# A change to a kernel

A Trainium2 kernel in raw Bass. Each change is traced through the code before it is run; then its result is given, and at the end why.

## The inputs

From the reference program:

~~~python
D_MODEL = 1024
BATCH = 1
SEQ = 512
DEPTH = 1
PLE_DIM = 256
D_FF = 2816
N_HEADS = 8
N_KV_HEADS = 2
HEAD_DIM = 64
HEADS_PER_GROUP = N_HEADS // N_KV_HEADS
NSA_WIDTH = N_HEADS * HEAD_DIM
KV_WIDTH = N_KV_HEADS * HEAD_DIM
S5_WIDTH = D_MODEL - NSA_WIDTH
S5_GROUP = 16
S5_GROUPS = S5_WIDTH // S5_GROUP
S5_STATE = 64
CMP_LEN = 32
CMP_STRIDE = 16
CMP_HIDDEN = 256
SEL_BLOCK = 64
SEL_TOPK = 16
WINDOW = 512
Q_BLOCK = 128
ROPE_THETA = 10000.0
RMS_EPS = 1e-6
NEG = -1e30
BIG = 1e9
IN_COLS = NSA_WIDTH + 6 * KV_WIDTH + 3 * N_HEADS + S5_WIDTH
DEPTH_2 = 2
D_RG = D_MODEL
RG_HEADS = 8
RG_HEAD_DIM = D_RG // RG_HEADS
D_ML = D_MODEL
ML_HEADS = 4
ML_HEAD_DIM = D_ML // ML_HEADS
D_MIX = D_RG + D_ML
D_IN = 2 * D_RG + 3 * D_ML
CONV_WIDTH = 4
RG_C = 8.0
ML_CHUNK = 128
EPS = 1e-6
_drawn_inputs = setup_inputs
def setup_inputs(seed=0):
    out = dict(first_inputs(seed))
    for name, value in second_inputs(seed + 1).items():
        if name != "x":
            out[name + "_2"] = value
    return out
def setup_inputs(seed=0):
    import zlib
    import numpy as np
    out = dict(_drawn_inputs(seed))
    spreads = {}
    factors = {'norm_ffn1': 2.755,
     'norm_mix': 3.773,
     'cmp_pe_k': 8.0,
     'cmp_pe_v': 3.057,
     's5_a_re': 64.0,
     's5_a_im': 2.874,
     's5_log_dt': 2.899,
     's5_b_re': 4.05,
     's5_b_im': 4.067,
     's5_c_re': 4.102,
     's5_c_im': 4.021,
     's5_b_glu': 8.0,
     'norm_ffn2': 3.112,
     'norm_ple': 6.803,
     'norm_g_2': 8.0,
     'rg_conv_b_2': 5.302,
     'rg_w_a_2': 2.871,
     'rg_b_a_2': 23.766,
     'rg_b_x_2': 8.0,
     'ml_conv_b_2': 8.0,
     'ml_w_if_2': 8.0,
     'ml_norm_g_2': 8.0,
     'final_g_2': 8.15}
    for name, (base, spread) in spreads.items():
        noise = np.random.default_rng([zlib.crc32(name.encode()), seed]).standard_normal(out[name].shape)
        drawn = base * np.exp(spread * noise) if base else spread * noise
        out[name] = jnp.asarray(drawn.astype(out[name].dtype))
    for name, factor in factors.items():
        out[name] = (out[name] * factor).astype(out[name].dtype)
    return out
~~~

## The kernel

This version passes the check below. Parts that the changes do not touch are left out, as marked.

~~~python
from contextlib import ExitStack
import numpy as np
import concourse.bass as bass
from concourse import mybir
ALU = mybir.AluOpType
ACT = mybir.ActivationFunctionType
F32 = mybir.dt.float32
F32R = mybir.dt.float32r
AXX = mybir.AxisListType.X
P = 128
T = 512
KD = 8
NEG = -1e30
EPS = 1e-6
VEC_COLS = [
    ("norm_ffn1", 8), ("norm_mix", 8), ("norm_ffn2", 8), ("norm_ple", 8), ("norm_final", 8),
    ("a_re", 16), ("a_im", 16), ("log_dt", 16), ("s5_d", 4), ("b_glu", 4), ("pe_k", 16), ("pe_v", 16),
# ... lines 18 to 26 left out
CONST_COLS = [("cos", T), ("sin", T), ("ident", P), ("ones", P), ("rot", P), ("causal", P),
              ("cneg", 128), ("c01", 128), ("sel_i", P), ("sel_f", P)]
# ... lines 29 to 31 left out
    CONST_AT[_name] = (_n, _w)
    _n += _w
NCONST = _n
def adas(half, i):
    if half == 0:
        return 2 if i >= 10 else 0
    return 0 if i > 10 else 3 if i < 8 else 2
def out2_order():
    return [(m, c) for c in range(2) for m in range(5)] + [(m, c) for m in range(5, 8) for c in range(2)]
def plan():
    out = []
    def ffn(z):
        for half in range(2):
            for mi in range(11):
                out.extend(("w13" + z, (half * 11 + mi) * 2 + x, 1024, True) for x in range(2))
# ... lines 47 to 54 stand in the diff
    out.extend(("w_pg", m, 1024, True) for m in range(8))
    for l in range(2):
        for part in (0, 2, 1):
            out.extend(("w_in2", 40 * l + 8 * part + m, 1024, True) for m in range(8))
        out.extend(("ml_wqk", 4 * l + c, 1024, False) for c in range(4))
        out.extend(("ml_wv", 2 * l + c, 1024, False) for c in range(2))
        out.extend(("ml_wvT", 2 * l + c, 1024, False) for c in range(2))
        out.extend(("w_in2", 40 * l + 8 * part + m, 1024, True) for part in (3, 4) for m in range(8))
        out.extend(("w_out2", 16 * l + 2 * m + c, 1024, True) for m, c in out2_order())
    return out
class Queue:
    def __init__(self, sem):
        self.sem, self.n, self.ops, self.seen = sem, 0, [], {}
    def wait(self, *tokens):
        for t in tokens:
            if t is None:
                continue
            if isinstance(t, list):
# ... lines 73 to 78 left out
    def __call__(self, fn, *tokens, sig=True):
        self.wait(*tokens)
        if sig:
# ... lines 82 to 87 left out
    def last(self):
        return (self.sem, self.n)
def program(nc, D, out):
    ctx = ExitStack()
    with ctx:
# ... lines 93 to 105 left out
        HNH, HNL = tiles_(sb("HNH", KD * T, F32R)), tiles_(sb("HNL", KD * T, F32R))
        HX = place("HX", at_hn, 2 * KD * T)
        TMPf = sb("TMP", 4 * T)
        TMP = tiles_(TMPf)
        SQf = sb("SQ", 2 * T)
        SQ = tiles_(SQf)
        ACC = sb("ACC", T)[:, :]
        RSf = sb("RS", 2 * T)
        RS, RR = RSf[:, 0:T], RSf[:, T:2 * T]
        CONST = sb("CONST", NCONST)
# ... lines 116 to 118 left out
        TOK = sb("TOK", 8)[:, :]
# ... lines 120 to 123 left out
        NSLOT, SLOT = 3, 1408
        RAW = sb("RAW", NSLOT * SLOT)
        NW = 3
        WHI, WLO = sb("WHI", NW * SLOT, F32R), sb("WLO", NW * SLOT, F32R)
# ... lines 128 to 130 left out
        PS = [ctx.enter_context(nc.psum_tensor(f"PS{b}", [P, T], F32)) for b in range(8)]
        def const(name):
            a, w = CONST_AT[name]
            return CONST[:, a:a + w]
        def vec(name, i=None, n=1):
            a, w = VEC_AT[name]
            return VEC[:, a:a + w] if i is None else VEC[:, a + i:a + i + n]
        COS, SIN, IDENT, ONES, ROT = (const(n) for n in ("cos", "sin", "ident", "ones", "rot"))
# ... lines 139 to 148 left out
        def fetch():
# ... lines 150 to 153 left out
            src = D[name] if i is None else D[name][i]
# ... lines 155 to 157 left out
            sp.ops.append(lambda e: e.dma_start(raw, src).then_inc(slot_sem[s], 16))
            tok = (slot_sem[s], 16 * (k // NSLOT + 1))
# ... lines 160 to 165 left out
            hi, lo = WHI[:, w * SLOT:w * SLOT + n], WLO[:, w * SLOT:w * SLOT + n]
            th = A(act, hi, raw, ACT.Copy, tok, w_free[w])
            tl = TT(dve, lo, raw, hi.bitcast(F32), ALU.subtract, th)
# ... lines 169 to 189 left out
        def chunk(name, i, shape):
            raw, s, tok = ask(name, i, False)
            return shaped(raw, shape), s, tok
# ... lines 193 to 195 left out
        def wchunk(name, i, k, m=P):
            hi, lo, w, th, tl = ask(name, i, True)
            return shaped(hi, (k, m)), shaped(lo, (k, m)), w, th, tl
        def wrelease(w, *tokens):
            w_free[w] = list(tokens)
            ahead()
        own = [0]
        def load(dst, src, q=sp, *tokens):
            s = sem(f"s_ld{own[0]}")
            own[0] += 1
            q.wait(*tokens)
            q.ops.append(lambda e: e.dma_start(dst, src).then_inc(s, 16))
            return (s, 16)
        banks = [(b, []) for b in range(7)]
        STAT = PS[7]
        def take():
            b, tokens = banks.pop(0)
            pe.wait(*tokens)
            return b
        def give(b, *tokens):
            banks.append((b, list(tokens)))
        def mm(o, l, r, start=True, stop=True, *tokens, sig=False):
            return pe(lambda e: e.matmul(o, l, r, start=start, stop=stop, skip_group_check=True), *tokens, sig=sig)
        def tr(o, i, ident, *tokens, sig=False):
            return pe(lambda e: e.transpose(o, i, ident), *tokens, sig=sig)
# ... lines 221 to 226 left out
        def dense3(o, w, xh, xl, xt, off=0, n=None, start=True, stop=True):
            hi, lo, _, th, tl = w
# ... lines 229 to 235 left out
        def A(q, o, i, f, *tokens, **kw):
            return q(lambda e: e.activation(o, i, f, **kw), *tokens)
        def TT(q, o, a, b, op, *tokens):
            return q(lambda e: e.tensor_tensor(o, a, b, op), *tokens)
        def TS(q, o, a, s1, s2, op0, op1, *tokens):
            if op1 is None:
                return q(lambda e: e.tensor_scalar(o, a, s1, None, op0), *tokens)
            return q(lambda e: e.tensor_scalar(o, a, s1, s2, op0, op1), *tokens)
        def STT(o, a, s, b, op0, op1, *tokens):
            return dve(lambda e: e.scalar_tensor_tensor(out=o, in0=a, scalar=s, in1=b, op0=op0, op1=op1), *tokens)
        def RECIP(o, i, *tokens):
            return dve(lambda e: e.reciprocal(o, i), *tokens)
        def bc(ap, axis, shape):
            return ap.unsqueeze(axis).to_broadcast(shape)
        M_, A_, S_ = ALU.mult, ALU.add, ALU.subtract
        def everyone():
            return [pe.last, act.last, dve.last, pool.last]
        def ar(at, *shape):
            n = int(np.prod(shape))
            assert at + n <= NAR, (at, shape)
            v = AR[:, at:at + n]
            if len(shape) == 2:
                v = v.rearrange("p (a b) -> p a b", b=shape[1])
            if len(shape) == 3:
                v = v.rearrange("p (a b c) -> p a b c", b=shape[1], c=shape[2])
            return v
        t_vec = load(VEC[:, :], D["vecs"])
        t_xs = [load(H[:, 2 * c:2 * c + 2, :], D["xT"][:, 2 * c:2 * c + 2, :], act) for c in range(4)]
        t_const = load(CONST[:, :], D["consts"], act)
# ... lines 265 to 269 left out
        def square(k, acc, tok, scale=1.0):
# ... lines 271 to 285 left out
        def rstd_fast(dst, tokens_, n, ready, free, x=None):
# ... lines 287 to 294 left out
            d2 = RECIP(s2, s1, a)
            for j in range(4):
                t2 = mm(PS[b][:, P * j:P * j + P], TOK[:, 4 + j:5 + j].to_broadcast([P, P]), IDENT, True, True, d2, sig=j == 3)
# ... lines 298 to 339 left out
        tmp_free = [[], [], [], []]
        HIDHk, HIDLk = [HIDH[:, k, :] for k in range(11)], [HIDL[:, k, :] for k in range(11)]
        def ffn(w13, w2, xt, post, pre=None, side=lambda half, i: None):
            hid_free = pre
            for half in range(2):
                hidt = []
                for mi in range(11):
                    bs = []
# ... lines 348 to 379 left out
                hid_free = t
# ... lines 381 to 385 left out
        CpR, CpI = ar(6144, 16, 32), ar(6656, 16, 32)
# ... lines 387 to 393 left out
        def s5_params():
            dt, x, th, k, r, cs, sn, t1, t2, arr, aii, br, bi, den = (sm(i) for i in range(14))
# ... lines 396 to 450 left out
            while d < P:
                sh = [P, 16, d]
# ... lines 453 to 455 left out
                cw, sw = c1_.to_broadcast(sh), s1_.to_broadcast(sh)
                for o, (x1, x2), op in ((TC, (cw, sw), S_), (TSN, (sw, cw), A_)):
# ... lines 458 to 461 left out
                yield
            s5_ready.append(t)
        def softplus_neg(dst, x):
            y, z, z2, acc, t1 = (LA[:, 16 * i:16 * i + 16] for i in range(5))
            t = A(act, y, x, ACT.Abs, t_vec, dve.last)
            t = A(act, y, y, ACT.Exp, t, scale=-1.0)
            t = TS(dve, z, y, 2.0, None, A_, None, t)
            t = RECIP(z, z, t)
            t = TT(dve, z, z, y, M_, t)
            t = TT(dve, z2, z, z, M_, t)
            t = TS(dve, acc, z2, 1.0 / 19, 1.0 / 17, M_, A_, t)
            for n in (15, 13, 11, 9, 7, 5, 3, 1):
                t = TT(dve, acc, acc, z2, M_, t)
                t = TS(dve, acc, acc, 1.0 / n, None, A_, None, t)
            t = TT(dve, acc, acc, z, M_, t)
            t = TS(dve, t1, x, -1.0, 0.0, M_, ALU.max, t)
            return STT(dst, acc, 2.0, t1, M_, A_, t)
# ... lines 479 to 483 left out
        s5_ready = []
        params = s5_params()
        ca_ready = []
        def side(half, i):
            if half == 0 and i < 10:
                next(params, None)
                next(params, None)
            if (half, i) == (0, 9):
                ada_start(s5_ready)
                t = softplus_neg(CA, vec("rg_lam"))
                ca_ready.append(TS(dve, CA, CA, -8.0, None, M_, None, t))
            for _ in range(adas(half, i)):
                ada()
        xt_mix = [None] * KD
# ... lines 498 to 504 stand in the diff
        GT, GX = ar(18432, 4, 24), ar(18528, 4, 24)
        CM, CS = ar(18624, 32), ar(18656, 32)
        HIDc = ar(18688, 2, 64)
        KCC = ar(18816, 64)
        VC = ar(18880, 128)
        ST4 = ar(19008, 7, 4)
# ... lines 511 to 523 stand in the diff
                w = wchunk("w_inA", c, 8)
                b = take()
                t = dense3(PS[b][:, :], w, HNHk, HNLk, xt_mix)
                wrelease(w[2], t)
                yield b, t, need_rs()
        tiles = w_in_tiles()
        ut = []
        for m in range(4):
            b, t, r = next(tiles)
            a = TT(dve, U[:, m, :], PS[b][:, :], RS, M_, t, r, t_pre)
            give(b, a)
            ut.append(a)
        b = take()
        for j in range(4):
            t = tr(PS[b][:, P * j:P * j + P], RS[:, P * j:P * j + P], IDENT, r, t_const, sig=j == 3)
        t_rt = A(act, RT, PS[b][:, :].rearrange("p (j x) -> p j x", j=4)[:, :, 0], ACT.Copy, t, t_pre)
        give(b, t_rt)
        ot = [None] * 8
# ... lines 542 to 548 stand in the diff
            def tables(t16):
                return bc(TC[:, t16, :], 1, [P, 4, P]), bc(TSN[:, t16, :], 1, [P, 4, P])
            def drive(b, j):
                t16 = 2 * b + j
                y4, rows = t16 // 4, slice(32 * (t16 % 4), 32 * (t16 % 4) + 32)
                bR = take()
# ... lines 555 to 565 stand in the diff
                give(bR, d4)
                give(bI, d3)
                e1 = TT(pool, vr, vr, t1, A_, d1, d2)
                e2 = TT(pool, vi, vi, t2, S_, d3, d4)
                temp_free[k1], temp_free[k2] = [e1], [e2]
                return e1, e2
            def scan(b, c, vt, carry):
                cols = slice(P * c, P * c + P)
# ... lines 574 to 586 stand in the diff
                TT(dve, E2[:, 0, :], li_, se, M_)
                t = TT(dve, E2[:, 1, :], li_, ce, M_)
# ... lines 589 to 595 stand in the diff
                d1 = TT(pool, f4(t1), f4(vr), s4, M_, sc, temp_free[k1])
                d2 = TT(pool, f4(t2), f4(vi), s4, M_, temp_free[k2])
                d3 = TT(pool, f4(vr), f4(vr), c4, M_, d1)
                d4 = TT(pool, f4(vi), f4(vi), c4, M_, d2)
                def add():
                    e1 = TT(dve, vr, vr, t2, S_, d3)
                    e2 = TT(dve, vi, vi, t1, A_, d4)
                    temp_free[k1], temp_free[k2] = [e2], [e1]
                    return e1, e2
                return add
            def read(b, done):
                nonlocal bY
                y4 = b // 2
                if b % 2 == 0:
                    bY = take()
                for j in range(2):
# ... lines 612 to 643 stand in the diff
        s5g = s5()
        def s5_step(n=1):
            for _ in range(n):
                next(s5g, None)
# ... lines 648 to 787 stand in the diff
            K_ = KSL if kind == 1 else KW
            b = take()
            t = mm(PS[b][:, 0:nk], Q[r, i, P * qt:P * qt + P], K_[r, 0:nk], True, True,
                   kt["ksl"], kt["kw"], qt_[i], sig=True)
            u = unit[0] % 4
            unit[0] += 1
            st = ST4[:, u, :]
            d = TT(dve, PS[b][:, nk - P:nk], PS[b][:, nk - P:nk], const("causal"), A_, t)
            d = dve(lambda e: e.tensor_reduce(st[:, 0:1], PS[b][:, 0:nk], AXX, ALU.max, negate=True), d, p_free[u])
            a = A(act, PB[:, u, 0:nk], PS[b][:, 0:nk], ACT.Exp, d, p_free[u], bias=st[:, 0:1], accum_out=st[:, 1:2])
            give(b, a)
            def scale():
                d = RECIP(st[:, 2:3], st[:, 1:2], a)
                d = TT(dve, st[:, 3:4], st[:, 2:3], GT[:, qt, 8 * kind + 2 * i + hf:8 * kind + 2 * i + hf + 1], M_, d, gt)
                return TS(dve, PB[:, u, 0:nk], PB[:, u, 0:nk], st[:, 3:4], None, M_, None, d)
            return u, scale
        def flip(i, kind, qt, hf, u, tok):
            b = take()
# ... lines 806 to 853 stand in the diff
        sg = []
        for m in range(4):
            w, s, wt = chunk("w_glu", m, (4, P))
            b = take()
            t = dense(PS[b][:, :], [w[:, k, :] for k in range(4)], [U[:, k, :] for k in range(4)], wt, ot[4:8])
            release(s, t)
            a = A(act, TMP[:, m, :], PS[b][:, :], ACT.Sigmoid, t, tmp_free[m], bias=vec("b_glu", m))
            give(b, a)
            sg.append(a)
        for m in range(4):
            ot[4 + m] = TT(dve, U[:, m, :], U[:, m, :], TMP[:, m, :], M_, sg[m], t)
            tmp_free[m] = [ot[4 + m]]
        att_done = everyone()
        xt = [None] * KD
        post = next_norm("norm_ffn2", xt, lambda: att_done)
        rhs = [Q[:, i, :] for i in range(4)] + [U[:, i, :] for i in range(4)]
        for m in range(KD):
            w, s, wt = chunk("w_out", m, (8, P))
            b = take()
            t = dense(PS[b][:, :], [w[:, k, :] for k in range(8)], rhs, wt, ot)
# ... lines 874 to 878 left out
        WP = ar(0, 2, 1024)
        PT_ = ar(2048, 2, T)
        t_wp = load(AR[:, 0:2048], D["w_ple"], sp, att_done)
        t_p = load(PT_, D["pT"], sp)
        ffn("w13b", "w2b", xt, next_norm("norm_ple", xt_ple, lambda: x13[0]), pre=[t, att_done])
        ACC2 = ar(3072, T)
        for m in range(KD):
            b2 = take()
            t2 = dense(PS[b2][:, :], [WP[:, k, P * m:P * m + P] for k in range(2)], [PT_[:, k, :] for k in range(2)], t_wp, [t_p] * 2)
            w = wchunk("w_pg", m, 8)
            b = take()
            t = dense3(PS[b][:, :], w, HNHk, HNLk, xt_ple)
            wrelease(w[2], t)
            r = need_rs()
            q = m % 4
            d = TT(dve, TMP[:, q, :], PS[b][:, :], RS, M_, r, t, tmp_free[q])
# ... lines 895 to 910 left out
        t2 = colsum(ACC2, tb)
# ... lines 912 to 919 left out
        for l in range(2):
# ... lines 921 to 960 left out
            RX, IX, CX = Q2, K2, XC
# ... lines 962 to 968 left out
            pend = []
# ... lines 970 to 990 left out
            for m in range(8):
# ... lines 992 to 999 left out
                p1 = TT(pool, IX[:, hh, :], IX[:, hh, :], CX[:, hh, :], M_, itk[hh], ct[hh])
                q = hh % 4
                th = A(act, TMP[:, q, :], RX[:, hh, :], ACT.Tanh, rt[hh], t_ca, tmp_free[q], scale=ca)
                a = A(act, RX[:, hh, :], RX[:, hh, :], ACT.Exp, th, scale=ca)
                a2 = A(act, CX[:, hh, :], RX[:, hh, :], ACT.Square, a, p1, t_g)
# ... lines 1005 to 1008 left out
            for hh in range(8):
                d, p1, a = ax[hh]
                a2 = A(act, CX[:, hh, :], CX[:, hh, :], ACT.Sqrt, d, scale=-1.0)
# ... lines 1012 to 1031 left out
            for z, (dst, lst) in enumerate(((Q2, qtk), (K2, ktk))):
                for c in range(2):
                    w, s, wt = chunk("ml_wqk", 4 * l + 2 * z + c, (4, 256))
# ... lines 1035 to 1046 left out
            for c in range(2):
                w, s, wt = chunk("ml_wv", 2 * l + c, (4, 256))
# ... lines 1049 to 1059 left out
            for c in range(2):
                w, s, wt = chunk("ml_wvT", 2 * l + c, (4, 256))
# ... lines 1062 to 1182 left out
            RH = XR
# ... lines 1184 to 1187 left out
            for m in range(8):
# ... lines 1189 to 1200 left out
                d2 = STT(Q2[:, m, :], Q2[:, m, :], vec("ml_norm_g", 8 * l + m), RH[:, h, :], M_, M_, r)
                normed.append(TT(dve, Q2[:, m, :], Q2[:, m, :], K2[:, m, :], M_, d2, d))
            proj_done = t
            tmp_free = [[ts] for _ in range(4)]
            sq_free[:] = [ts, ts]
            for m in range(8):
                hi = A(act, HNH[:, m, :], Q2[:, m, :], ACT.Copy, normed[m], proj_done)
# ... lines 1208 to 1224 left out
        r1, _ = rstd_fast(RS, [ACC], 1024.0, [ta], None)
# ... lines 1226 to 1244 left out
def _tiles(w, mc):
    k, m = w.shape
    return np.ascontiguousarray(w.reshape(k // P, P, m // mc, mc).transpose(2, 1, 0, 3).reshape(m // mc, P, -1))
def _cols(v):
    return v.reshape(-1, P).T
def _consts():
# ... lines 1251 to 1256 left out
    c["sin"] = np.concatenate([-sin, sin, -sin, sin], 0)
# ... lines 1258 to 1262 left out
    tok = np.arange(4)[None, :, None] * P + i[:, None, None]
    end = np.arange(32)[None, None, :] * 16 + 31
    ok = (end <= tok) & (np.arange(32)[None, None, :] < 31)
    c["cneg"] = np.where(ok, 0.0, NEG).reshape(P, 128)
    c["c01"] = ok.astype(np.float32).reshape(P, 128)
    for z, n in enumerate(("sel_i", "sel_f")):
        s = np.zeros((P, P))
        for h in range(4):
            s[4 * z + h, 32 * h] = 1.0
        c[n] = s
    return np.ascontiguousarray(np.concatenate([c[n] for n, _ in CONST_COLS], 1).astype(np.float32))
def _layout(I):
    f = np.float32
    A = {}
    A["xT"] = np.ascontiguousarray(I["x"][0].T.reshape(8, P, T).transpose(1, 0, 2))
    A["pT"] = np.ascontiguousarray(I["p"][0, 0].T.reshape(2, P, T).transpose(1, 0, 2))
    for z, n in (("a", "ffn1"), ("b", "ffn2")):
        w1, w3 = (_tiles(I[f"{n}_w{k}"][0], P) for k in (1, 3))
        A["w13" + z] = np.ascontiguousarray(np.stack([w1, w3], 1).reshape(44, P, 1024))
        w2 = I[f"{n}_w2"][0]
        A["w2" + z] = np.concatenate([_tiles(w2[1408 * k:1408 * k + 1408], P) for k in range(2)], 0)
    perm = np.concatenate([h * 64 + np.arange(64) for i in range(4) for h in (i, 4 + i)])
# ... lines 1285 to 1294 stand in the diff
    for n in ("wk1", "wv1"):
        a = I["cmp_" + n][0]
        A[n] = np.concatenate([_tiles(a[512 * k:512 * k + 512], 256) for k in range(4)], 0)
    bc = np.zeros((P, 2048), f)
    for z, n in enumerate(("s5_b_re", "s5_b_im")):
        b = I[n][0]
        for g in range(32):
            y4, j, g2 = g // 8, (g % 8) // 2, g % 2
            bc[32 * j + 16 * g2:32 * j + 16 * g2 + 16, 512 * z + P * y4 + 64 * g2:512 * z + P * y4 + 64 * g2 + 64] = b[g].T
    for z, n in enumerate(("s5_c_re", "s5_c_im")):
        c = I[n][0]
        for g in range(32):
            t, g2 = g // 2, g % 2
            at = 1024 + 512 * z + 32 * t + 16 * g2
            bc[64 * g2:64 * g2 + 64, at:at + 16] = c[g].T
    A["s5_bc"] = bc
    A["w_glu"] = _tiles(I["s5_w_glu"][0], P)
    wo = I["w_out"][0]
    A["w_out"] = _tiles(np.concatenate([wo[:512][perm], wo[512:]], 0), P)
    A["w_pg"] = _tiles(I["w_ple_gate"][0], P)
    A["w_ple"] = _tiles(I["w_ple"][0], 1024)[0]
    A["c"] = np.ascontiguousarray(I["c_2"].reshape(1024))
    wa = np.concatenate([I["w_ada_2"][l].T.reshape(24, P, 1024) for l in range(2)], 0)
    A["w_ada"] = np.ascontiguousarray(wa)
    A["w_in2"] = np.concatenate([_tiles(I["w_in_2"][l], P) for l in range(2)], 0)
    A["rg_w"] = np.ascontiguousarray(np.stack([np.concatenate(
# ... lines 1321 to 1323 left out
    A["ml_wqk"] = np.ascontiguousarray(np.concatenate([heads4(I[n][l]) for l in range(2) for n in ("ml_w_q_2", "ml_w_k_2")]))
    A["ml_wv"] = np.ascontiguousarray(np.concatenate([heads4(I["ml_w_v_2"][l]) for l in range(2)]))
    A["ml_wvT"] = np.ascontiguousarray(np.concatenate([heads4(I["ml_w_v_2"][l].transpose(0, 2, 1)) for l in range(2)]))
    A["w_if"] = np.ascontiguousarray(np.stack([I["ml_w_if_2"][l].reshape(24, P, 8).transpose(1, 0, 2).reshape(P, 192) for l in range(2)]))
    A["w_out2"] = np.concatenate([_tiles(I["w_out_2"][l], P).reshape(8, P, 2, 1024).transpose(0, 2, 1, 3).reshape(16, P, 1024)
                                  for l in range(2)], 0)
    two = lambda a: np.concatenate([_cols(a[l]) for l in range(2)], 1)
    conv = lambda a: np.concatenate([_cols(a[l, i]) for l in range(2) for i in range(4)], 1)
# ... lines 1332 to 1346 left out
def kernel(**inputs):
    import concourse.bacc as bacc
    from concourse.bass_utils import run_bass_kernel_spmd
    I = {k: np.asarray(v) for k, v in inputs.items()}
    nc = bacc.Bacc("TRN2", target_bir_lowering=False, num_devices=1)
    arrays, D = {}, {}
    for name, a in _layout(I).items():
        arrays[f"in_{name}"] = a
        D[name] = nc.dram_tensor(f"in_{name}", a.shape, mybir.dt.from_np(a.dtype), kind="ExternalInput").ap()
# ... lines 1356 to 1360 left out
~~~

## The check

Each version is built for the chip and then run in the instruction-level simulator with its race detector on. The run must end, and the outputs must be finite and agree with the reference within bounds. A version can fail by a data race, a semaphore race, a deadlock, NaN or inf, wrong values, a read of memory that it has not written, or a refusal by the build. The simulator fills memory that was never written with NaN and refuses most reads of bytes that still belong to an earlier tile.

## Change 1, to the kernel above

~~~diff
--- before.py
+++ after.py
@@ -47,8 +47,9 @@
             out.extend(("w2" + z, half * 8 + m, 1408, True) for m in range(8))
     ffn("a")
     out.extend(("w_inA", c, 1024, True) for c in range(12))
-    out.extend((f"w_inV{z}", None, 1024 + 192 * z, True) for z in range(2))
-    out.extend((n, c, 1024, False) for n in ("wk1", "wv1") for c in range(4))
+    out.extend(("wk1", c, 1024, False) for c in range(4))
+    out.extend(("w_inV", z, 1120, True) for z in range(2))
+    out.extend(("wv1", c, 1024, False) for c in range(4))
     out.extend(("w_glu", m, 512, False) for m in range(4))
     out.extend(("w_out", m, 1024, False) for m in range(8))
     ffn("b")
@@ -498,7 +499,11 @@
         ffn("w13a", "w2a", xt, next_norm("norm_mix", xt_mix, lambda: x13[0]), side=side)
         t_s5, t_ca = s5_ready[0], ca_ready[0]
         t_pre = everyone()
-        V_ = [[ar(at_v, 2, T) for at_v in pair] for pair in ((9216, 10240), (11264, 12288), (5120, 19456))]
+        V_ = [[ar(at_v, 2, T) for at_v in pair] for pair in ((9216, 10240), (11264, 12288))]
+        XAp = ar(5120, 2, T)
+        XBp = ar(19456, 16, 2, 31)
+        CEf = ar(5120, 1024)
+        CE = CEf.rearrange("p (a b c) -> p a b c", b=8, c=32)
         Q = ar(13312, 4, T)
         KC, KSL, KW, VCT = (AR[:, 15360 + T * i:15360 + T * (i + 1)] for i in range(4))
         VT = ar(17408, 4, 256)
@@ -511,13 +516,9 @@
         E1, E2, E3 = ar(19040, 2, 2), ar(19048, 2, 2), ar(19056, 2, 2)
         RT = ar(19064, 4)
         WK2, WV2 = ar(19072, 2, 128), ar(19328, 2, 64)
-        PT = HX[:, 0:4096].rearrange("p (h k t) -> p h k t", h=2, k=4)
-        XBp = HX[:, 0:1984].rearrange("p (s i g c) -> p s i g c", s=2, i=16, g=2)
-        PB = HX[:, 4096:6144].rearrange("p (a t) -> p a t", t=T)
-        XAp = HX[:, 4096:5120].rearrange("p (g t) -> p g t", t=T)
-        CEf = HX[:, 6144:7168]
-        CE = CEf.rearrange("p (a b c) -> p a b c", b=8, c=32)
-        PTC = HX[:, 7168:8192].rearrange("p (a b) -> p a b", b=T)
+        PTb = [HX[:, 2048 * i:2048 * i + 2048].rearrange("p (k t) -> p k t", t=T) for i in range(3)] + [TMP]
+        PB = HX[:, 6144:8192].rearrange("p (a t) -> p a t", t=T)
+        PTC = [KC, VCT]
         t_wg = load(AR[:, 19072:19456], D["small_w"], act, t_pre)
         def w_in_tiles():
             for c in range(12):
@@ -542,7 +543,7 @@
         def s5():
             temps = [SQ[:, 0, :], SQ[:, 1, :], RR, ACC]
             temp_free = [[sq_free[0], sq_free[1], acc_free[0]] for _ in range(4)]
-            c_done = [None] * 3
+            c_done = [None] * 2
             bY = None
             def f4(x):
                 return x.rearrange("p (c t) -> p c t", t=P)
@@ -555,11 +556,11 @@
                 tR = mm(PS[bR][:, :], SBr[rows, y4, :], U[rows, y4, :], True, True, ut[y4], t_sb, sig=True)
                 bI = take()
                 tI = mm(PS[bI][:, :], SBi[rows, y4, :], U[rows, y4, :], True, True, sig=True)
-                vr, vi = V_[b % 3][0][:, j, :], V_[b % 3][1][:, j, :]
+                vr, vi = V_[b % 2][0][:, j, :], V_[b % 2][1][:, j, :]
                 c4, s4 = tables(t16)
                 k1, k2 = 2 * j, 2 * j + 1
                 t1, t2 = temps[k1], temps[k2]
-                d1 = TT(dve, f4(vr), f4(PS[bR][:, :]), c4, M_, tR, c_done[b % 3], t_s5, t_pre)
+                d1 = TT(dve, f4(vr), f4(PS[bR][:, :]), c4, M_, tR, c_done[b % 2], t_s5, t_pre)
                 d2 = TT(dve, f4(t1), f4(PS[bI][:, :]), s4, M_, tI, temp_free[k1])
                 d3 = TT(dve, f4(vi), f4(PS[bI][:, :]), c4, M_)
                 d4 = TT(dve, f4(t2), f4(PS[bR][:, :]), s4, M_, temp_free[k2])
@@ -574,13 +575,13 @@
                 for j in range(2):
                     rho = RHO[:, 2 * b + j:2 * b + j + 1].to_broadcast([P, P])
                     for z in range(2):
-                        v = V_[b % 3][z][:, j, cols]
+                        v = V_[b % 2][z][:, j, cols]
                         ini = 0.0 if c == 0 else E3[:, z, j:j + 1]
                         sc = dve(lambda e, v=v, rho=rho, ini=ini: e.tensor_tensor_scan(
                             out=v, data0=rho, data1=v, initial=ini, op0=M_, op1=A_), vt[j][z], carry)
                 if c == 3:
                     return sc, None
-                lr_, li_ = V_[b % 3][0][:, :, P * c + P - 1], V_[b % 3][1][:, :, P * c + P - 1]
+                lr_, li_ = V_[b % 2][0][:, :, P * c + P - 1], V_[b % 2][1][:, :, P * c + P - 1]
                 ce, se = TC[:, 2 * b:2 * b + 2, P - 1], TSN[:, 2 * b:2 * b + 2, P - 1]
                 TT(dve, E1[:, 0, :], lr_, ce, M_, sc)
                 TT(dve, E1[:, 1, :], lr_, se, M_)
@@ -589,7 +590,7 @@
                 TT(dve, E3[:, 0, :], E1[:, 0, :], E2[:, 0, :], S_, t)
                 return sc, TT(dve, E3[:, 1, :], E1[:, 1, :], E2[:, 1, :], A_)
             def back(b, j, sc):
-                vr, vi = V_[b % 3][0][:, j, :], V_[b % 3][1][:, j, :]
+                vr, vi = V_[b % 2][0][:, j, :], V_[b % 2][1][:, j, :]
                 c4, s4 = tables(2 * b + j)
                 k1, k2 = 2 * j, 2 * j + 1
                 t1, t2 = temps[k1], temps[k2]
@@ -612,32 +613,29 @@
                     t16 = 2 * b + j
                     r = 32 * (t16 % 4)
                     o = PS[bY][r:r + 32, :]
-                    mm(o, CpR[:, t16, :], V_[b % 3][0][:, j, :], True, False, done[j][0])
-                    tY = mm(o, CpI[:, t16, :], V_[b % 3][1][:, j, :], False, True, done[j][1], sig=True)
-                c_done[b % 3] = tY
+                    mm(o, CpR[:, t16, :], V_[b % 2][0][:, j, :], True, False, done[j][0])
+                    tY = mm(o, CpI[:, t16, :], V_[b % 2][1][:, j, :], False, True, done[j][1], sig=True)
+                c_done[b % 2] = tY
                 if b % 2:
                     ot[4 + y4] = STT(U[:, y4, :], U[:, y4, :], vec("s5_d", y4), PS[bY][:, :], M_, A_, tY)
                     give(bY, ot[4 + y4])
             vt, adds = {}, {}
             for b in range(-1, 9):
-                carry = None
-                for c in range(4) if 0 <= b < 8 else (2,):
-                    if c == 2:
-                        done = [add() for add in adds.pop(b - 1, ())]
-                        if done:
-                            yield
-                        if b + 1 < 8:
-                            vt[b + 1] = []
-                            for j in range(2):
-                                vt[b + 1].append(drive(b + 1, j))
-                                yield
-                        if done:
-                            read(b - 1, done)
-                            yield
-                    if 0 <= b < 8:
-                        sc, carry = scan(b, c, vt[b], carry)
+                carry = sc = None
+                for c in range(4 if 0 <= b < 8 else 0):
+                    sc, carry = scan(b, c, vt[b], carry)
+                    yield
+                if b >= 1:
+                    done = [add() for add in adds.pop(b - 1)]
+                    yield
+                    read(b - 1, done)
+                    yield
+                if b + 1 < 8:
+                    vt[b + 1] = []
+                    for j in range(2):
+                        vt[b + 1].append(drive(b + 1, j))
                         yield
-                if 0 <= b < 8:
+                if sc is not None:
                     adds[b] = [back(b, j, sc) for j in range(2)]
             sq_free[0] = temp_free[0] + temp_free[1]
             sq_free[1] = acc_free[0] = sq_free[0] + temp_free[2] + temp_free[3]
@@ -648,140 +646,160 @@
         def rope(b, t, dst, scale, q):
             a = STT(TMP[:, q, :], PS[b][:, :], scale, RS, M_, M_, t, r, tmp_free[q])
             give(b, a)
-            b2 = take()
-            t2 = mm(PS[b2][:, :], ROT, TMP[:, q, :], True, True, a, t_const, sig=True)
-            p1 = TT(pool, dst, TMP[:, q, :], COS, M_, a, t_pre)
-            d = TT(dve, TMP[:, q, :], PS[b2][:, :], SIN, M_, t2, p1)
-            give(b2, d)
-            d2 = TT(pool, dst, dst, TMP[:, q, :], A_, d)
-            tmp_free[q] = [d2]
-            return d2
-        s5_step(2)
-        qt_, kt = [], {}
-        names = [("q", 0), ("q", 1), ("q", 2), ("q", 3), ("kc", KC), ("ksl", KSL), ("kw", KW), ("vc", VCT)]
-        pend = None
-        for i, (nm, dst) in enumerate(names):
-            b, t, r = next(tiles)
-            if pend is not None:
-                pend()
-            s5_step(3)
-            if nm == "vc":
-                a = TT(dve, VCT, PS[b][:, :], RS, M_, t, r, t_pre)
-                give(b, a)
-                kt["vc"] = a
-                pend = None
-            elif nm == "q":
-                def pend(b=b, t=t, m=dst, i=i):
-                    qt_.append(rope(b, t, Q[:, m, :], 0.125, i % 4))
-            else:
-                def pend(b=b, t=t, d=dst, nm=nm, i=i):
-                    kt[nm] = rope(b, t, d, 1.0, i % 4)
-        vtt = [None] * 4
-        for z in range(2):
-            hi, lo, wi, th, tl = wchunk(f"w_inV{z}", None, 8, P + 24 * z)
-            for tt in range(4):
-                b = take()
-                o = PS[b][:, 0:P + 24 * z]
-                for k in range(8):
-                    xh, xl = HNH[:, k, P * tt:P * tt + P], HNL[:, k, P * tt:P * tt + P]
-                    mm(o, xh, hi[:, k, :], k == 0, False, th, xt_mix[k][0])
-                    mm(o, xh, lo[:, k, :], False, False, tl)
-                    t = mm(o, xl, hi[:, k, :], False, k == 7, xt_mix[k][1], sig=k == 7)
-                vtt[tt] = A(act, VT[:, tt, P * z:P * z + P], PS[b][:, 0:P], ACT.Copy, t, t_rt, t_pre, scale=RT[:, tt:tt + 1])
-                a2 = vtt[tt]
-                if z:
-                    a2 = A(act, GX[:, tt, :], PS[b][:, P:P + 24], ACT.Copy, t, scale=RT[:, tt:tt + 1])
-                give(b, a2)
-                s5_step(2)
-            wrelease(wi, t)
-        t_z = t
-        gt = A(act, GT, GX, ACT.Sigmoid, a2)
-        xa_free = None
-        hid_free = None
-        kc_t = vc_t = None
-        for z, (src, tok, pe_name, wname) in enumerate((("kc", kt["kc"], "pe_k", "wk1"), ("vc", kt["vc"], "pe_v", "wv1"))):
-            srct = KC if z == 0 else VCT
+            def rest():
+                b2 = take()
+                t2 = mm(PS[b2][:, :], ROT, TMP[:, q, :], True, True, a, t_const, sig=True)
+                p1 = TT(pool, dst, TMP[:, q, :], COS, M_, a, t_pre)
+                d = TT(dve, TMP[:, q, :], PS[b2][:, :], SIN, M_, t2, p1)
+                give(b2, d)
+                d2 = TT(pool, dst, dst, TMP[:, q, :], A_, d)
+                tmp_free[q] = [d2]
+                return d2
+            return rest
+        xa = [None]
+        xbt, xb_free, hidc_free, cmp_t = {}, [None], [None], {}
+        def pairs_of(z):
+            src, tok = (KC, kt["kc"]) if z == 0 else (VCT, kt["vc"])
             lt = []
             for g in range(2):
-                lt.append(load(XAp[0:64, g, :], srct[64 * g:64 * g + 64, :], act, tok, xa_free, t_z))
-                lt.append(load(XAp[64:128, g, 0:T - 1], srct[64 * g:64 * g + 64, 1:T], act))
+                lt.append(load(XAp[0:64, g, :], src[64 * g:64 * g + 64, :], act, tok, xa[0], t_pre))
+                lt.append(load(XAp[64:128, g, 0:T - 1], src[64 * g:64 * g + 64, 1:T], act))
+            return lt
+        def positions(z, lt):
             for g in range(2):
                 for a_ in range(2):
                     v = XAp[:, g, :].rearrange("p (c r two) -> p r c two", r=8, two=2)[:, :, a_:a_ + 31, 0]
-                    xa_free = TT(dve, XBp[:, z, 8 * a_:8 * a_ + 8, g, :], v,
-                                 bc(vec(pe_name, 8 * a_, 8), 2, [P, 8, 31]), A_, lt, t_z)
-            s5_step(2)
+                    xa[0] = TT(dve, XBp[:, 8 * a_:8 * a_ + 8, g, :], v,
+                               bc(vec(("pe_k", "pe_v")[z], 8 * a_, 8), 2, [P, 8, 31]), A_, lt, xb_free[0], t_pre)
+            xbt[z] = xa[0]
+        def compress(z):
             bs = [take(), take()]
             for c in range(4):
-                w, s, wt = chunk(wname, c, (4, 256))
+                w, s, wt = chunk(("wk1", "wv1")[z], c, (4, 256))
                 for mt in range(2):
                     for i in range(4):
                         ii = 4 * c + i
                         t = mm(PS[bs[mt]][:, 0:62], w[:, i, P * mt:P * mt + P],
-                               XBp[:, z, ii, :, :].rearrange("p g c -> p (g c)"), ii == 0, ii == 15, wt, xa_free, sig=i == 3)
+                               XBp[:, ii, :, :].rearrange("p g c -> p (g c)"), ii == 0, ii == 15, wt, xbt[z], sig=i == 3)
                 release(s, t)
+            xb_free[0] = t
             for mt in range(2):
-                hc = A(act, HIDc[:, mt, 0:62], PS[bs[mt]][:, 0:62], ACT.Gelu_apprx_tanh, t, hid_free, t_pre)
+                hc = A(act, HIDc[:, mt, 0:62], PS[bs[mt]][:, 0:62], ACT.Gelu_apprx_tanh, t, hidc_free[0], t_pre)
                 give(bs[mt], hc)
-            b = take()
+            def rest():
+                b = take()
+                if z == 0:
+                    for mt in range(2):
+                        t = mm(PS[b][:, 0:62], WK2[:, mt, :], HIDc[:, mt, 0:62], mt == 0, mt == 1, hc, t_wg, sig=mt == 1)
+                    cmp_t[z] = A(act, KCC[:, 0:62], PS[b][:, 0:62], ACT.Copy, t, t_pre)
+                else:
+                    for g in range(2):
+                        for mt in range(2):
+                            t = mm(PS[b][0:31, 64 * g:64 * g + 64], HIDc[:, mt, 31 * g:31 * g + 31], WV2[:, mt, :],
+                                   mt == 0, mt == 1, hc, t_wg, sig=mt == 1)
+                    cmp_t[z] = A(act, VC[0:31, :], PS[b][0:31, 0:128], ACT.Copy, t, t_pre)
+                give(b, cmp_t[z])
+                hidc_free[0] = t
+            return rest
+        s5_step(2)
+        qt_, kt = [], {}
+        names = [("kc", KC), ("vc", VCT), ("ksl", KSL), ("kw", KW), ("q", 0), ("q", 1), ("q", 2), ("q", 3)]
+        pend = []
+        def turn():
+            nm, rest = pend.pop(0)
+            t = rest()
+            if nm == "q":
+                qt_.append(t)
+            else:
+                kt[nm] = t
+            return nm
+        for i, (nm, dst) in enumerate(names):
+            b, t, r = next(tiles)
+            if nm == "vc":
+                kt["vc"] = TT(dve, VCT, PS[b][:, :], RS, M_, t, r, t_pre)
+                give(b, kt["vc"])
+            else:
+                pend.append((nm, rope(b, t, Q[:, dst, :] if nm == "q" else dst, 0.125 if nm == "q" else 1.0, i % 4)))
+            if (nm == "vc" or len(pend) > 1) and turn() == "kc":
+                lt = pairs_of(0)
+            if i == 3:
+                positions(0, lt)
+                lt = pairs_of(1)
+            s5_step(2)
+        rest = compress(0)
+        positions(1, lt)
+        turn()
+        vtt = [None] * 4
+        bs = [take() for _ in range(4)]
+        for z in range(2):
+            hi, lo, wi, th, tl = wchunk("w_inV", z, 4, 280)
+            for tt in range(4):
+                o = PS[bs[tt]][:, 0:280]
+                for k in range(4):
+                    kk = 4 * z + k
+                    xh, xl = HNH[:, kk, P * tt:P * tt + P], HNL[:, kk, P * tt:P * tt + P]
+                    mm(o, xh, hi[:, k, :], kk == 0, False, th, xt_mix[kk][0])
+                    mm(o, xh, lo[:, k, :], False, False, tl)
+                    t = mm(o, xl, hi[:, k, :], False, kk == 7, xt_mix[kk][1], sig=k == 3)
+                if z:
+                    vtt[tt] = A(act, VT[:, tt, :], PS[bs[tt]][:, 0:256], ACT.Copy, t, t_rt, t_pre, scale=RT[:, tt:tt + 1])
+                    a2 = A(act, GX[:, tt, :], PS[bs[tt]][:, 256:280], ACT.Copy, t, scale=RT[:, tt:tt + 1])
+                    give(bs[tt], a2)
+                s5_step()
+            wrelease(wi, t)
             if z == 0:
-                for mt in range(2):
-                    t = mm(PS[b][:, 0:62], WK2[:, mt, :], HIDc[:, mt, 0:62], mt == 0, mt == 1, hc, t_wg, sig=mt == 1)
-                kc_t = A(act, KCC[:, 0:62], PS[b][:, 0:62], ACT.Copy, t, t_pre)
-                give(b, kc_t)
-            else:
-                for g in range(2):
-                    for mt in range(2):
-                        t = mm(PS[b][0:31, 64 * g:64 * g + 64], HIDc[:, mt, 31 * g:31 * g + 31], WV2[:, mt, :],
-                               mt == 0, mt == 1, hc, t_wg, sig=mt == 1)
-                vc_t = A(act, VC[0:31, :], PS[b][0:31, 0:128], ACT.Copy, t, t_pre)
-                give(b, vc_t)
-            hid_free = t
-            s5_step(2)
-        cneg = const("cneg").rearrange("p (q c) -> p q c", c=32)
-        c01 = const("c01").rearrange("p (q c) -> p q c", c=32)
-        cet = []
-        for qt in range(4):
-            ce = CE[:, qt, :, :].rearrange("p (i f) c -> p f i c", f=2)
-            for hf in range(2):
-                b = take()
-                r = slice(64 * hf, 64 * hf + 64)
-                for i in range(4):
-                    t = mm(PS[b][:, 32 * i:32 * i + 31], Q[r, i, P * qt:P * qt + P], KCC[r, 31 * hf:31 * hf + 31],
-                           True, True, qt_[i], kc_t, sig=i == 3)
-                v = PS[b][:, 0:128].rearrange("p (h c) -> p h c", c=32)[:, :, 0:31]
-                d = TT(dve, ce[:, hf, :, 0:31], v, bc(cneg[:, qt, 0:31], 1, [P, 4, 31]), A_, t, t_z)
-                give(b, d)
-        CEa = CEf.rearrange("p (a c) -> p a c", c=32)[:, :, 0:31]
-        sh = [P, 32, 31]
-        t = dve(lambda e: e.tensor_reduce(CM, CEa, AXX, ALU.max), d)
-        t = TT(dve, CEa, CEa, bc(CM, 2, sh), S_, t)
-        t = A(act, CEa, CEa, ACT.Exp, t)
-        for qt in range(4):
-            t2 = TT(dve, CE[:, qt, :, 0:31], CE[:, qt, :, 0:31], bc(c01[:, qt, 0:31], 1, [P, 8, 31]), M_, t)
-        t = dve(lambda e: e.tensor_reduce(CS, CEa, AXX, A_), t2)
-        t = TS(dve, CS, CS, 1e-30, None, ALU.max, None, t)
-        t = RECIP(CS, CS, t)
-        CS4 = CS.rearrange("p (q h) -> p q h", h=8)
-        t = TT(dve, CS4, CS4, GT[:, :, 0:8], M_, t, gt)
-        ce_t = TT(dve, CEa, CEa, bc(CS, 2, sh), M_, t)
-        s5_step(2)
-        xb_done = pe.last
-        pt_free = [[xb_done], [xb_done]]
-        ptc_free = [None, None]
-        p_free = [[xa_free] for _ in range(4)]
+                rest()
+        t_z = t
+        rest = compress(1)
+        gt = A(act, GT, GX, ACT.Sigmoid, a2)
+        ce_t = [None]
+        def weigh():
+            cneg = const("cneg").rearrange("p (q c) -> p q c", c=32)
+            c01 = const("c01").rearrange("p (q c) -> p q c", c=32)
+            for qt in range(4):
+                ce = CE[:, qt, :, :].rearrange("p (i f) c -> p f i c", f=2)
+                for hf in range(2):
+                    b = take()
+                    r = slice(64 * hf, 64 * hf + 64)
+                    for i in range(4):
+                        t = mm(PS[b][:, 32 * i:32 * i + 31], Q[r, i, P * qt:P * qt + P], KCC[r, 31 * hf:31 * hf + 31],
+                               True, True, qt_[i], cmp_t[0], sig=i == 3)
+                    v = PS[b][:, 0:128].rearrange("p (h c) -> p h c", c=32)[:, :, 0:31]
+                    d = TT(dve, ce[:, hf, :, 0:31], v, bc(cneg[:, qt, 0:31], 1, [P, 4, 31]), A_, t, xa[0])
+                    give(b, d)
+                yield
+            CEa = CEf.rearrange("p (a c) -> p a c", c=32)[:, :, 0:31]
+            sh = [P, 32, 31]
+            t = dve(lambda e: e.tensor_reduce(CM, CEa, AXX, ALU.max), d)
+            t = TT(dve, CEa, CEa, bc(CM, 2, sh), S_, t)
+            t = A(act, CEa, CEa, ACT.Exp, t)
+            yield
+            for qt in range(4):
+                t2 = TT(dve, CE[:, qt, :, 0:31], CE[:, qt, :, 0:31], bc(c01[:, qt, 0:31], 1, [P, 8, 31]), M_, t)
+            t = dve(lambda e: e.tensor_reduce(CS, CEa, AXX, A_), t2)
+            t = TS(dve, CS, CS, 1e-30, None, ALU.max, None, t)
+            t = RECIP(CS, CS, t)
+            yield
+            CS4 = CS.rearrange("p (q h) -> p q h", h=8)
+            t = TT(dve, CS4, CS4, GT[:, :, 0:8], M_, t, gt)
+            ce_t[0] = TT(dve, CEa, CEa, bc(CS, 2, sh), M_, t)
+        pt_free = [[t_z], [t_z], [t_z], list(tmp_free)]
+        ptc_free = [xa[0], xa[0]]
+        p_free = [[t_z] for _ in range(4)]
         unit = [0]
         bOs = {}
         def compressed(i):
             for hf in range(2):
                 b = take()
                 for qt in range(4):
-                    t = tr(PS[b][0:31, P * qt:P * qt + P], CE[:, qt, 2 * i + hf, 0:31], IDENT, ce_t, t_const, sig=qt == 3)
-                a = A(act, PTC[0:31, hf, :], PS[b][0:31, :], ACT.Copy, t, ptc_free[hf], t_z)
+                    t = tr(PS[b][0:31, P * qt:P * qt + P], CE[:, qt, 2 * i + hf, 0:31], IDENT, ce_t[0], t_const, sig=qt == 3)
+                a = A(act, PTC[hf][0:31, :], PS[b][0:31, :], ACT.Copy, t, ptc_free[hf])
                 give(b, a)
                 yield
-                ptc_free[hf] = mm(PS[bOs[i]][64 * hf:64 * hf + 64, :], VC[0:31, 64 * hf:64 * hf + 64], PTC[0:31, hf, :],
-                                  False, True, a, vc_t, sig=True)
+                ptc_free[hf] = mm(PS[bOs[i]][64 * hf:64 * hf + 64, :], VC[0:31, 64 * hf:64 * hf + 64], PTC[hf][0:31, :],
+                                  False, True, a, cmp_t[1], sig=True)
+            ot[i] = A(act, Q[:, i, :], PS[bOs[i]][:, :], ACT.Copy, ptc_free[0], ptc_free[1])
+            give(bOs[i], ot[i])
         def scores(i, kind, qt, hf):
             nk = P * (qt + 1)
             r = slice(64 * hf, 64 * hf + 64)
@@ -806,48 +824,51 @@
             for kb in range(qt + 1):
                 t = tr(PS[b][:, P * kb:P * kb + P], PB[:, u, P * kb:P * kb + P], IDENT, tok, sig=kb == qt)
             p_free[u] = [t]
-            a = A(act, PT[:, hf, 0:qt + 1, P * qt:P * qt + P],
-                  PS[b][:, 0:P * (qt + 1)].rearrange("p (k t) -> p k t", t=P), ACT.Copy, t, pt_free[hf])
+            n = 2 * (kind % 2) + hf
+            assert pt_free[n] is not None
+            a = A(act, PTb[n][:, 0:qt + 1, P * qt:P * qt + P],
+                  PS[b][:, 0:P * (qt + 1)].rearrange("p (k t) -> p k t", t=P), ACT.Copy, t, pt_free[n])
             give(b, a)
             return a
         def values(i, kind, hf, a):
-            if i not in bOs:
-                bOs[i] = take()
+            n = 2 * (kind % 2) + hf
             for kb in range(4):
+                if i not in bOs:
+                    bOs[i] = take()
                 t = mm(PS[bOs[i]][64 * hf:64 * hf + 64, P * kb:T], VT[:, kb, P * (kind - 1) + 64 * hf:P * (kind - 1) + 64 * hf + 64],
-                       PT[:, hf, kb, P * kb:T], kind == 1 and kb == 0, False, a, vtt[kb], sig=kb == 3)
-            pt_free[hf] = [t]
-        scaled, turned, todo = [], [], []
+                       PTb[n][:, kb, P * kb:T], kind == 1 and kb == 0, False, a, vtt[kb], sig=True)
+                if kb == 3:
+                    pt_free[n] = [t]
+                yield
+            if kind == 2 and hf == 1:
+                yield from compressed(i)
+        scaled, turned, closing = [], [], []
         work = [(i, kind, qt, hf) for i in range(4) for kind in (1, 2) for qt in range(4) for hf in range(2)]
-        closing = []
-        for x in work + [None] * 6:
+        side_work = weigh()
+        for n, x in enumerate(work + [None] * 3):
             if x is not None:
                 scaled.append((x,) + scores(*x))
+            if n == 1:
+                rest()
             if len(scaled) > 1 or x is None and scaled:
                 y, u, scale = scaled.pop(0)
                 turned.append((y, u, scale()))
             if len(turned) > 2 or x is None and turned:
                 y, u, tok = turned.pop(0)
-                todo.append((y, flip(*y, u, tok)))
-            if len(todo) > 1 or x is None and todo:
-                (i, kind, qt, hf), a = todo.pop(0)
+                (i, kind, qt, hf), a = y, flip(*y, u, tok)
                 if qt == 3:
-                    values(i, kind, hf, a)
-                    if kind == 2 and hf == 1:
-                        closing.append((i, compressed(i)))
-            if closing:
-                i, c = closing[0]
-                if next(c, 0) == 0:
+                    pt_free[2 * (kind % 2) + hf] = None
+                    closing.append(values(i, kind, hf, a))
+            for _ in range(1 + (len(closing) > 1)):
+                if closing and next(closing[0], 0) == 0:
                     closing.pop(0)
-                    ot[i] = A(act, Q[:, i, :], PS[bOs[i]][:, :], ACT.Copy, ptc_free[0], ptc_free[1])
-                    give(bOs[i], ot[i])
+            if n > 1:
+                next(side_work, None)
             s5_step()
-        while closing:
-            i, c = closing.pop(0)
+        for c in closing:
             for _ in c:
                 pass
-            ot[i] = A(act, Q[:, i, :], PS[bOs[i]][:, :], ACT.Copy, ptc_free[0], ptc_free[1])
-            give(bOs[i], ot[i])
+        tmp_free = [[x for y in pt_free for x in y] for _ in range(4)]
         s5_step(100)
         for m in range(4):
             ot[4 + m] = A(act, U[:, m, :], U[:, m, :], ACT.Gelu_apprx_tanh, ot[4 + m])
@@ -1285,10 +1306,10 @@
     heads = [h for i in range(4) for h in (i, 4 + i)]
     w = I["w_in"][0]
     part = lambda k: w[:, 512 + 128 * k:640 + 128 * k]
-    A["w_inA"] = _tiles(np.concatenate([w[:, 1304:1816], w[:, perm], part(0), part(2), part(4), part(1)], 1), P)
+    A["w_inA"] = _tiles(np.concatenate([w[:, 1304:1816], part(0), part(1), part(2), part(4), w[:, perm]], 1), P)
     wg = w[:, 1280:1304].reshape(1024, 8, 3)[:, heads, :].transpose(0, 2, 1).reshape(1024, 24)
-    A["w_inV0"] = _tiles(part(3), P)[0]
-    A["w_inV1"] = _tiles(np.concatenate([part(5), wg], 1), P + 24)[0]
+    wv = np.concatenate([part(3), part(5), wg], 1)
+    A["w_inV"] = np.concatenate([_tiles(wv[512 * z:512 * z + 512], 280) for z in range(2)], 0)
     wk2 = I["cmp_wk2"][0]
     A["small_w"] = np.ascontiguousarray(np.concatenate(
         [_tiles(np.concatenate([wk2, wk2], 1), P)[0], _tiles(I["cmp_wv2"][0], 64)[0]], 1))
~~~

### Trace

1. Diff, in order.
   - `plan()`: `wk1` ×4, then `w_inV` ×2 of 1120 columns, then `wv1` ×4.
   - AR map: V_ drops its third pair (5120, 19456). XAp takes 5120, XBp takes 19456 and CE aliases 5120.
   - HX: PTb[0..2] plus TMP, and PB at 6144. PTC becomes KC and VCT.
   - s5: two V buffers, and the order becomes scan, add, read, drive, back.
   - Rope is split. Compression becomes `pairs_of`, `positions` and `compress`. V projections hold four banks.
   - `weigh` becomes a generator, as does `values`. The attention lags change, and tmp_free is rebuilt.
   - `_layout`: w_inA columns are reordered and w_inV is split along K.

2. Weights. Code order is 12 w_inA tiles, `compress(0)` (wk1), w_inV 0 and 1, `compress(1)` (wv1), then w_glu, which equals the plan. `_tiles(wv[512z:512z+512], 280)` gives [1,128,4·280=1120]. `wchunk("w_inV", z, 4, 280)` shapes the same, and 1120 ≤ SLOT 1408. The w_inA columns are u, part 0, 1, 2, 4, q, and names are kc, vc, ksl, kw, q. Before, kc was part 0, ksl 2, kw 4, vc 1, so the match holds. Prefetch internals are left out.

3. AR space. XAp and CE use 5120..6143, below CpR at 6144. XBp holds 16·2·31=992, so 19456..20447, inside the old V tile's end of 20480 and above WV2's end at 19456. V_ ends at 13311, below Q. First accesses of XAp and XBp carry `t_pre`.

4. s5 with two buffers. Trip b=-1 drives 0. Trip 0 scans 0, drives 1 and runs back(0). Trip 1 scans 1, then `adds.pop(0)`, read(0) sets `c_done[0]=tY`, drive(2) writes V_[0] with d1 waiting `c_done[0]`; d3 follows on the same DVE FIFO. Trip 7 scans, pops 6, reads 6, and runs back(7). Trip 8 has `range(0)`, pops 7, and `sc is None` skips back. Can a temp be overwritten between back(b) and its add? drive(b+2) comes after add(b), which sets `temp_free[k1], temp_free[k2] = [e2], [e1]`; back(b) itself waits for drive(b+1)'s pool tokens. No overlap exists.

5. Rope turns. i=0: pend=[kc]. i=1 (vc): turn kc, so `kt["kc"]` exists for pairs_of(0), and `kt["vc"]` is already set. i=3: turn ksl, positions(0), pairs_of(1), which waits `xa[0]` before refilling XAp. i=4: kw. i=5,6,7: q0, q1, q2. The extra `turn()` gives q3. TMP row 0 is rewritten at i=4 after kc's turn set tmp_free[0]; row 2 at i=6 after ksl (i=3); row 3 at i=7 after kw (i=4). `rest` captures its own b-free values `a, q, dst`.

6. Does `positions` read an unloaded column? The upper half lacks column 511, but index 0 of `two` takes even columns only, up to 510. XBp is refilled by positions(1) after compress(0), whose `xb_free[0] = t` is waited. HIDc in compress(1) waits `hidc_free[0]`, set by the first `rest()` in the z=0 branch. The second `rest()` runs at n=1 and sets `cmp_t[1]`.

7. Bank supply: banks are 7, and an empty list would break the build. In the V loop bs holds at most 4, s5 may hold bY, and `drive` takes bR and bI: at most 4+1+2=7. Even that fits. The z=0 `rest()` needs at most 4+1+1=6. Later, bOs, bY and drive need fewer.

8. V accumulation: `kk==0` starts each of four separate banks; z=1 uses start=False, and no other group enters these held banks. 280 fp32 is 1120 B, within 2 KiB. The Trainium skill's PSUM page has start clear bits over the whole bank and touched quadrants, which is harmless here. ACT copies wait the z=1 `k == 3` token. Apart from the split that fills it, which PE waits for through `xt_mix`, only PE reads HN, and matmuls complete in program order (TensorE page), so `t_z` covers all HN reads; PB and PTb[0..2] wait `t_z`.

9. TMP as PTb[3]: `list(tmp_free)` holds the final d2 tokens, taken after q3's turn. Each d2 follows PE's read through d. Nested lists reach `wait` in older code too (`pre=[t, att_done]`), and its list branch is printed in part. At the end every pt_free entry is `[t]`, so the flattening yields tokens, and the glu sigmoid's TMP write waits for them.

10. KC and VCT as PTC: the DMAs that read them are in `lt`, and positions(0) and (1) on DVE wait both sets; `ptc_free` starts as the later `xa[0]`. CE overwrites XAp on DVE after the same token.

11. The assertion `pt_free[n] is not None`. Item k is flipped at n=k+3. Item 6 creates values at 9: kb0 at 9, kb1 and kb2 at 10, kb3 at 11 and removal. Item 7: kb0..3 at 12..15, removal at 16. Item 14: kb0 at 17, kb1–2 at 18, kb3 at 19. Item 15: kb0..3 at 20..23. Reuse comes at n=19 and 20 for slots 2 and 3 (ready 11, 15), and at 27 and 28 for slots 0 and 1 (ready 19, 23). compressed(0) advances at 24 and twice at 25, where it finishes. For i=1: item 22 gets kb0–1 at 26 and kb2–3 at 27; item 23 kb0 at 28, kb3 at 31; item 30 finishes kb3 at 35 and item 31 at 39. Reuse is at 35, 36, 43, 44. The pattern then repeats with period 16, so the assertion holds.

12. PB and drain. scores(k+4) runs at n=k+4, flip(k) at k+3, so `p_free[u]` is set first. Three None trips flip 61, 62, 63, and `for c in closing` finishes the rest. FIFO `closing[0]` keeps kind 1's start before kind 2; halves lie in different quadrants.

13. `weigh` runs n=2..8, so `ce_t[0]` exists before compressed(0) at 24. Its reads of Q are on PE before the `ptc_free` tokens that ACT waits for when overwriting Q[i]. Each score tile for i is also issued earlier. CE entries 0:31 are all written before the reduce.

14. Weighing. Nothing traced gives an unordered access or an empty bank list. The riskiest new access is the reuse of TMP as a probability buffer, closed by `pt_free = [[t_z], [t_z], [t_z], list(tmp_free)]` and the rebuilt `tmp_free`; next is the bank supply. The left-out prefetch lines remain the main doubt. The forecast is a pass.

Verdict before the run: it passes the check (chance of passing: 88 in 100).

### Result

The version passed the check.

## Why change 1 passed

A near version failed with a data race:

~~~text
RaceCondition: Single-core race (core 0)
WRITE(TMP_53) without proper synchronization with prior op READ(TMP_53) which is PE instruction #2293, but this WRITE is only synchronized with PE instructions through #2292.
Prior Instruction I-10019 :  PE Matmult out=[dt.float32@PS1_set+32768:[[512, 64], [1, 512]]] in=[dt.float32@TMP_53_set:[[2048, 128], [1, 512]], dt.float32@AR_63_set+17472:[[20800, 128], [1, 64]]] start_tensor_calc=True stop_tensor_calc=False tile_size=(128, 64) tile_position=(0, 64)  update:S[s_pe]++1
[cut]
~~~

From that version to this one:

~~~diff
--- before.py
+++ after.py
@@ -826,4 +826,5 @@
             p_free[u] = [t]
             n = 2 * (kind % 2) + hf
+            assert pt_free[n] is not None
             a = A(act, PTb[n][:, 0:qt + 1, P * qt:P * qt + P],
                   PS[b][:, 0:P * (qt + 1)].rearrange("p (k t) -> p k t", t=P), ACT.Copy, t, pt_free[n])
@@ -857,7 +858,9 @@
                 (i, kind, qt, hf), a = y, flip(*y, u, tok)
                 if qt == 3:
+                    pt_free[2 * (kind % 2) + hf] = None
                     closing.append(values(i, kind, hf, a))
-            if closing and next(closing[0], 0) == 0:
-                closing.pop(0)
+            for _ in range(1 + (len(closing) > 1)):
+                if closing and next(closing[0], 0) == 0:
+                    closing.pop(0)
             if n > 1:
                 next(side_work, None)
~~~

The fragile place is the reuse of a `PTb` slot. `flip` writes slot `n = 2 * (kind % 2) + hf` while `values` reads it from a generator spread over trips. `pt_free[n]` becomes the new token only when kb 3 is issued, so a slow drain leaves an old token there.

With one advance per trip, item 22 (i=1, kind 1, hf 0) is read on trips 31 to 34 and popped on 35. Item 23 (hf 1) is read on 36 to 39. The flip of item 33 comes on trip 36, ahead of those reads, and writes slot 3, which is `TMP`, with item 7's token.

The message fits. The read is of `TMP_53` with `AR_63_set+17472`, which is VT's 17408 plus 64: kind 1, hf 1, kb 0. It uses tile position (0, 64). It is PE #2293, one past the #2292 that the write had waited for. That the pair is items 23 and 33 is likely; the message does not name them.

`for _ in range(1 + (len(closing) > 1))` brings item 23's kb 3 to trip 31. The `None` mark and the assert turn a late drain into a build error. The deciding rule comes from the code: a wait on a stored token does not cover reads that the engine issues after the instruction the token stands for.

On a chip. No chip run of this version is shown, and a pass in the simulator leaves that open.

The trace in hindsight. The forecast was right. Step 11 decided it by running the generators with the double advance: slots 2 and 3 are ready at 27 and 31 and reused at 35 and 36, slots 0 and 1 ready at 35 and 39 and reused at 43 and 44. The recount agrees. The bank supply of step 7 suffices, since the version builds, and the pass settles it for this schedule. Step 2 left the prefetch internals open, and step 9 rested on a `wait` list branch printed only in part; the run passed with both.

To carry over. When reads of a reused buffer move into a generator drained over later trips, count the trip of the last read against the trip of the next write to that slot, over several periods, because the stored free token is stale until that read is issued.
